# A change to a kernel

A Trainium2 kernel in raw Bass. Each change is traced through the code before it is run; then its result is given, and at the end why.

## The inputs

From the reference program:

~~~python
D_MODEL = 1024
BATCH = 1
SEQ = 1024
DEPTH = 1
DEC_BATCH = 1
DEC_SEQ = 32
PAST_LEN = 128
CHUNK = 64
D_POOL = 512
N_POOL_GROUPS = 4
POOL_GROUP = D_POOL // N_POOL_GROUPS
POOL_WINDOWS = (2, 4, 8, 16)
POOL_HIST = max(POOL_WINDOWS) - 1
D_CONV = 512
CONV_WIDTH = 31
CONV_HIST = CONV_WIDTH - 1
N_EXPERT_GROUPS = 4
EXPERTS_PER_GROUP = 8
TOP_K_INNER = 2
D_EXPERT = 256
IN_COLS = D_POOL + 2 * D_CONV + 2 * D_MODEL
RMS_EPS = 1e-6
LN_EPS = 1e-5
kernel_name = "gated_pool_conformer_hiermoe_stream"
_drawn_inputs = setup_inputs
def setup_inputs(seed: int = 0) -> dict:
    key = jax.random.key(seed)
    ks = jax.random.split(key, 24)
    n = lambda k, s, sc: jax.random.normal(k, s, jnp.float32) * sc
    G, E, F = N_EXPERT_GROUPS, EXPERTS_PER_GROUP, D_EXPERT
    return {
        'x_prompt': n(ks[0], (BATCH, SEQ, D_MODEL), 1.0),
        'x_sample': n(ks[1], (DEC_BATCH, DEC_SEQ, D_MODEL), 1.0),
        'state_pool': n(ks[2], (DEPTH, DEC_BATCH, POOL_HIST, D_POOL), 1.0),
        'state_conv': n(ks[3], (DEPTH, DEC_BATCH, CONV_HIST, D_CONV), 0.5),
        'g_mix': 1.0 + n(ks[4], (DEPTH, D_MODEL), 0.05),
        'w_in': n(ks[5], (DEPTH, D_MODEL, IN_COLS), D_MODEL ** -0.5),
        'w_pool_grp': n(ks[6], (DEPTH, N_POOL_GROUPS, POOL_GROUP, POOL_GROUP), POOL_GROUP ** -0.5),
        'pool_scale': 1.0 + n(ks[7], (DEPTH, D_POOL), 0.1),
        'w_pool_out': n(ks[8], (DEPTH, D_POOL, D_MODEL), D_POOL ** -0.5),
        'w_dw': n(ks[9], (DEPTH, CONV_WIDTH, D_CONV), CONV_WIDTH ** -0.5),
        'b_dw': n(ks[10], (DEPTH, D_CONV), 0.02),
        'ln_g': 1.0 + n(ks[11], (DEPTH, D_CONV), 0.05),
        'ln_b': n(ks[12], (DEPTH, D_CONV), 0.02),
        'w_conv_out': n(ks[13], (DEPTH, D_CONV, D_MODEL), D_CONV ** -0.5),
        'w_out': n(ks[14], (DEPTH, D_MODEL, D_MODEL), D_MODEL ** -0.5),
        'g_ffn': 1.0 + n(ks[15], (DEPTH, D_MODEL), 0.05),
        'w_rg': n(ks[16], (DEPTH, D_MODEL, G), D_MODEL ** -0.5),
        'b_rg': n(ks[17], (DEPTH, G), 0.01),
        'w_re': n(ks[18], (DEPTH, D_MODEL, G * E), D_MODEL ** -0.5),
        'b_re': n(ks[19], (DEPTH, G * E), 0.01),
        'w_gate': n(ks[20], (DEPTH, G, E, D_MODEL, F), D_MODEL ** -0.5),
        'w_up': n(ks[21], (DEPTH, G, E, D_MODEL, F), D_MODEL ** -0.5),
        'w_down': n(ks[22], (DEPTH, G, E, F, D_MODEL), F ** -0.5),
        'g_final': 1.0 + n(ks[23], (D_MODEL,), 0.05),
    }
def setup_inputs(seed=0):
    import zlib
    import numpy as np
    out = dict(_drawn_inputs(seed))
    spreads = {}
    factors = {'ln_b': 4.574, 'b_re': 3.455, 'b_rg': 5.94}
    for name, (base, spread) in spreads.items():
        noise = np.random.default_rng([zlib.crc32(name.encode()), seed]).standard_normal(out[name].shape)
        drawn = base * np.exp(spread * noise) if base else spread * noise
        out[name] = __import__('jax').numpy.asarray(drawn.astype(out[name].dtype))
    for name, factor in factors.items():
        out[name] = (out[name] * factor).astype(out[name].dtype)
    return out
~~~

## The kernel

This version passes the check below. Parts that the changes do not touch are left out, as marked.

~~~python
from contextlib import ExitStack
import concourse.bass as bass
from concourse import mybir
ACT = mybir.ActivationFunctionType
ALU = mybir.AluOpType
AX = mybir.AxisListType
F32 = mybir.dt.float32
F32R = mybir.dt.float32r
BF16 = mybir.dt.bfloat16
U32 = mybir.dt.uint32
I32 = mybir.dt.int32
P = 128
D = 1024
KD = D // P
SEQ = 1024
DEC = 32
LN_W = 272
T = SEQ + DEC
TILES = (T + P - 1) // P
LAST = T - (TILES - 1) * P
# ... lines 21 to 25 left out
GR = D_POOL // P
# ... lines 27 to 33 left out
E = 8
GE = G * E
F = 256
KF = F // P
NR = G + GE
CAP = 104
# ... lines 40 to 47 stand in the diff
WIDE = max(b - a for a, b in BATCHES)
RMS_EPS = 1e-6
LN_EPS = 1e-5
def build(nc, I, O):
    with ExitStack() as ctx:
        def sem(name):
            return ctx.enter_context(nc.semaphore(name))
# ... lines 55 to 60 left out
        def at(name, shape, dt, offset):
            return nc.alloc_sbuf_tensor_at(name, shape, dt, offset=offset)
# ... lines 63 to 67 left out
        HT = KD * T
        r_h = region((2 * HT + P - DEC) * 4)
        r_m = region(max(KD * T, TILES * D) * 4)
        r_uv = region(GR * (UW + VW) * 4)
        r_yp = region(2 * GR * T * 4)
        r_w = region(6 * KD * P * 4)
        r_s = region(2 * T * 4)
        r_wo = region(KD * P * 4)
        hT = at("hT", [P, 2 * HT + P - DEC], F32R, r_h)
# ... lines 77 to 81 left out
        U = at("U", [P, GR, UW], F32, r_m)
        C = at("C", [P, GR, CWID], F32, r_uv)
        V = at("V", [P, GR, VW], F32, r_uv + GR * UW * 4)
        xs = at("xs", [P, XS, D], F32, r_yp)
        xn = at("xn", [P, XN, D], F32, r_yp + XS * D * 4)
        g_mix_b = at("g_mix_b", [P, D], F32, r_yp + (XS + XN) * D * 4)
        squares = at("squares", [P, D], F32, r_s)
        first_root = at("first_root", [P, 1], F32, r_s + 2 * D * 4)
        r_x = r_m + 30304
        W_AT = [(r_w + s * 4096, r_w + 12288 + s * 4096) for s in range(3)] + [(r_x, r_s + 4096)]
        w_raw = [at(f"w_raw{s}", [P, KD, P], F32, a) for s, (a, b) in enumerate(W_AT)]
        w_lo = [at(f"w_lo{s}", [P, KD, P], F32R, a) for s, (a, b) in enumerate(W_AT)]
        w_hi = [at(f"w_hi{s}", [P, KD, P], F32R, b) for s, (a, b) in enumerate(W_AT)]
# ... lines 95 to 103 left out
        d_hi = at("d_hi", [P, GR, T], F32R, r_yp)
        d_lo = at("d_lo", [P, GR, T], F32R, r_yp + GR * T * 4)
        y_hi = at("y_hi", [P, GR, T], F32R, r_yp)
        y_lo = at("y_lo", [P, GR, T], F32R, r_yp + GR * T * 4)
# ... lines 108 to 110 left out
        x1 = at("x1", [P, TILES, D], F32, r_m)
        S = at("S", [P, 2, T], F32, r_s)
# ... lines 113 to 115 left out
        xr = at("xr", [P, 2, 512], F32, r_s)
        WO_AT = [[r_yp + q * 2 * T * 4 for q in range(4)], [r_uv + q * 8192 for q in range(4)]]
        wo_raw = [[at(f"wo_raw{h}{q}", [P, 2, 512], F32, o) for q, o in enumerate(WO_AT[h])] for h in range(2)]
        wo_lo = [[at(f"wo_lo{h}{q}", [P, 2, 512], F32R, o) for q, o in enumerate(WO_AT[h])] for h in range(2)]
        wo_hi = [[at(f"wo_hi{h}{q}", [P, 2, 512], F32R, o + 4096) for q, o in enumerate(WO_AT[h])] for h in range(2)]
        Gc = [at(f"Gc{j}", [P, T], F32, r_yp + (2 + j) * T * 4) for j in range(6)] + [S[:, 0, :], S[:, 1, :]]
        conv_out = at("conv_out", [32, 2, D_CONV], F32, r_s + T * 4)
# ... lines 123 to 132 left out
        h2 = at("h2", [P, 2, D], F32, r_w)
        h2T = at("h2T", [P, 2, KD, P], F32, r_w + 8192)
        g_ffn_b = at("g_ffn_b", [P, D], F32, r_w + 16384)
        w_r = at("w_r", [P, KD, NR], F32, r_w + 20480)
        b_r = at("b_r", [P, NR], F32, r_w + 21632)
        L = at("L", [P, TILES, NR], F32, r_w + 21792)
        squares2 = at("squares2", [P, D], F32, r_s + 4096)
        cur = [r_wo]
        def const(name, shape, dt=F32, start=None):
            if start is not None:
                cur[0] = start
            n = 2 if dt is BF16 else 4
# ... lines 145 to 164 left out
        m1 = const("m1", N9, start=r_s + 8192)
# ... lines 166 to 168 left out
        assert cur[0] <= r_s + 8448
        tg = const("tg", [P, WIDE, G], start=r_w + 23104)
# ... lines 171 to 177 left out
        assert cur[0] <= r_w + 24576
        Ek = const("Ek", [P, 2, TILES, GE], start=r_yp + 28320)
        A = const("A", [P, TILES, GE], BF16)
        tmp = const("tmp", [P, 2, WIDE, GE])
        assert cur[0] <= r_yp + 32768
        slot_f = const("slot_f", [P, CAP], start=r_yp + 32768)
# ... lines 184 to 189 left out
        ge8 = const("ge8", [P, PASSES - 1])
        assert cur[0] <= r_yp + 33792
        slot_rows = const("slot_rows", [P, 2, TILES, 2, GE], BF16, start=r_uv + 32768)
        assert cur[0] <= r_yp
        w_off = [r_yp, r_h, r_h + 24576, r_uv]
        wgu = [at(f"wgu{u}", [P, 2, KD, F], F32, w_off[u]) for u in range(WB)]
# ... lines 196 to 207 stand in the diff
        AT_hi = at("AT_hi", [P, KF, P], F32R, r_w + 2048)
        AT_lo = at("AT_lo", [P, KF, P], F32R, r_w + 3072)
        wdn_hi = [at("wdn_hi0", [P, D], F32R, r_w + 20480), at("wdn_hi1", [P, D], F32R, r_w + 12288)]
        end_hi = [at(f"end_hi{c}", [P, D], F32R, r_h + 49152 + c * 4096) for c in range(KF)]
        wdn_lo = [at(f"wdn_lo{u}", [P, KF, D], F32R, w_off[u] + 16384) for u in range(WB)]
        yy = at("yy", [P, TILES, 2, D], F32, r_uv)
        assert r_uv + TILES * 2 * D * 4 <= r_w + 24576
        wts = const("wts", [P, TILES, 2], start=r_h + 65536)
        g_idx = const("g_idx", [P, GE])
        wrap = const("wrap", [P, GE])
        found = const("found", [P, GE])
        s_idx = const("s_idx", [P, GE])
        g_now = const("g_now", [P, 4], U32)
# ... lines 221 to 227 stand in the diff
        YK = nc.dram_tensor("YK", (2 * T, D), F32, kind="Internal").ap()
        ps = ctx.enter_context(nc.psum_tensor("ps", [P, 8, 512], F32))
        s_const = sem("s_const")
        s_x = [sem(f"s_x{b}") for b in range(XS)]
        s_w = [sem(f"s_w{q}") for q in range(4)]
        s_grpw = sem("s_grpw")
# ... lines 234 to 306 left out
        s_ek = sem("s_ek")
        s_lo = sem("s_lo")
        s_np = sem("s_np")
        s_where = sem("s_where")
        s_rows = sem("s_rows")
        s_prep = sem("s_prep")
# ... lines 313 to 319 stand in the diff
        s_athi = sem("s_athi")
        s_dnhi = sem("s_dnhi")
        s_dnlo = sem("s_dnlo")
        s_down = sem("s_down")
        s_yA = sem("s_yA")
        s_yD = sem("s_yD")
        s_gc = sem("s_gc")
        s_f1 = sem("s_f1")
        s_gfin = sem("s_gfin")
# ... lines 329 to 333 left out
        s_ps = sem("s_ps")
        s_fa = sem("s_fa")
        s_fo = sem("s_fo")
        s_tri = sem("s_tri")
        s_ct = sem("s_ct")
        s_wl = [sem(f"s_wl{u}") for u in range(WB)]
# ... lines 340 to 345 stand in the diff
        s_yy = [sem(f"s_yy{t}") for t in range(TILES)]
        w_in_v = I["w_in"][0].rearrange("(k p) m -> p k m", p=P)
        xp = I["x_prompt"][0]
        block = ctx.enter_context(nc.Block())
        def x_rows(t):
            return (xp[t * P:(t + 1) * P, :], P) if t < TILES - 1 else (I["x_sample"][0], LAST)
        def wait(eng, s, v):
            if not isinstance(v, int) or v > 0:
                eng.wait_ge(s, v)
# ... lines 355 to 363 left out
        def rounds(eng, one):
            one(0)
            eng.wait_ge(s_np, 1)
            n = eng.value_load(np_i[0:1, 0:1], min_val=1, max_val=PASSES)
            with eng.If(n > 1):
                with eng.Fori(1, n) as p:
                    one(p)
# ... lines 371 to 376 stand in the diff
            if a < SEQ:
                e = min(b, SEQ)
                out.append((0, hist + a, e - a))
            if b > SEQ:
                s = max(a, SEQ)
                out.append((s - a, 2 * hist + s, b - s))
# ... lines 383 to 387 left out
        GATE_C = GATE_P + D
# ... lines 389 to 397 left out
        AT_PANEL = {p: m for m, p in enumerate(PANELS)}
# ... lines 399 to 407 left out
        EV_A = {p: i + 1 for i, p in enumerate(ev_A)}
        EV_D = {p: i + 1 for i, p in enumerate(ev_D)}
# ... lines 410 to 432 left out
        w_po_v = I["w_pool_out"][0].rearrange("(k p) m -> p k m", p=P)
        w_co_v = I["w_conv_out"][0].rearrange("(k p) m -> p k m", p=P)
        w_out_v = I["w_out"][0].rearrange("(k p) m -> p k m", p=P)
# ... lines 436 to 439 left out
            return KD - 1 + next(c + 1 for c in range(CHUNKS) if t < M_TILES[c][1] or c == CHUNKS - 1)
        TAIL = [TILES - 1] + list(range(TILES - 1))
        LN_PIECES = [(a, min(LN_W, CWID - a)) for a in range(0, CWID, LN_W)]
        ADDED = [t for t in TAIL if t not in SUMMED]
        def total(t, n):
# ... lines 445 to 456 stand in the diff
        def _(sp):
            def panel_load(m):
                s, K = slot_of(m), depth(m)
                if m > FIRST:
                    sp.wait_ge(s_mm, mm_count(slot_before(m), 2))
# ... lines 462 to 464 left out
            def residual_load(n):
                h, t = divmod(n, TILES)
                src, rows = x_rows(t)
                sp.dma_start(xr[0:rows, n % 2, :], src[:, h * 512:(h + 1) * 512]).then_inc(s_xr[n % 2], 16)
            for t in range(TILES):
                src, n = x_rows(t)
                if t >= XS:
                    sp.wait_ge(s_xn, t - XS + 1)
                sp.dma_start(xs[0:n, t % XS, :], src).then_inc(s_x[t % XS], 16)
                if t == 0:
                    sp.dma_start(g_mix_b[:], I["g_mix"][0].partition_broadcast(P)).then_inc(s_const, 16)
                if t in (2, 3, 4):
                    panel_load(t - 2)
                if t == 5:
                    for q, v in enumerate(("b_dw", "ln_g", "ln_b", "pool_scale")):
                        sp.dma_start(vec_in[q * GR:(q + 1) * GR, :],
                                     I[v][0].rearrange("(g p) -> g p", p=P)).then_inc(s_hist, 16)
                    sp.dma_start(hist_in[:, 2, :], I["w_dw"][0]).then_inc(s_hist, 16)
                    sp.dma_start(hist_in[0:PH, 0, :], I["state_pool"][0, 0]).then_inc(s_hist, 16)
                    sp.dma_start(hist_in[0:HIST, 1, :], I["state_conv"][0, 0]).then_inc(s_hist, 16)
                if t == 6:
                    panel_load(3)
            sp.dma_start(grp_raw[:], I["w_pool_grp"][0].rearrange("g c d -> c g d")).then_inc(s_grpw, 16)
# ... lines 488 to 512 left out
            sp.dma_start(g_ffn_b[:], I["g_ffn"][0].partition_broadcast(P)).then_inc(s_rc, 16)
            sp.dma_start(g_col[:], I["g_ffn"][0].rearrange("(p c) -> p c", p=P)).then_inc(s_rc, 16)
            sp.dma_start(w_r[:, :, 0:G], I["w_rg"][0].rearrange("(p c) g -> p c g", p=P)).then_inc(s_rc, 16)
            sp.dma_start(w_r[:, :, G:NR], I["w_re"][0].rearrange("(p c) g -> p c g", p=P)).then_inc(s_rc, 16)
            sp.dma_start(b_r[:, 0:G], I["b_rg"][0].partition_broadcast(P)).then_inc(s_rc, 16)
            sp.dma_start(b_r[:, G:NR], I["b_re"][0].partition_broadcast(P)).then_inc(s_rc, 16)
# ... lines 519 to 525 left out
            def store(i, t):
                n = P if t < TILES - 1 else LAST
                dst = O["y_prompt"][0, t * P:(t + 1) * P, :] if t < TILES - 1 else O["y_sample"][0]
                sp.wait_ge(s_fo, i + 1)
                sp.dma_start(dst, x1[0:n, t, :]).then_inc(s_out, 16)
            gate_v = I["w_gate"][0].rearrange("g e (p c) f -> (g e) p c f", p=P)
# ... lines 532 to 541 stand in the diff
                           7: ((2, 0),), 8: ((2, 1),)}
            for n in range(2 * TILES):
                h, t = divmod(n, TILES)
                if n >= 2:
                    sp.wait_ge(s_res, n - 1)
                    residual_load(n)
                if h == 1 and t >= 2:
                    h2_store(t - 2)
                    for e, part in EARLY_LOADS[t]:
                        sp.wait_ge(s_o, TILES + 3 * e)
                        load(e, 0, e, part)
            h2_store(TILES - 2)
            load(2, 0, 2, 2)
            h2_store(TILES - 1)
            sp.wait_ge(s_o, 2 * TILES)
# ... lines 557 to 563 stand in the diff
            sp.wait_ge(s_np, 1)
            n_pass = sp.value_load(np_i[0:1, 0:1], min_val=1, max_val=PASSES)
            with sp.If(n_pass > 1):
                with sp.Fori(1, n_pass) as p:
# ... lines 568 to 573 stand in the diff
                n = P if t < TILES - 1 else LAST
                sp.dma_start(yy[0:n, t], YK.rearrange("(t k) d -> t k d", k=2)[t * P:t * P + n]).then_inc(s_yy[t], 16)
            for i, t in enumerate(TAIL):
                store(i, t)
            sp.wait_ge(s_out, 16 * TILES)
            sp.wait_ge(s_tail, 64)
        @block.gpsimd
        def _(pool):
# ... lines 582 to 619 left out
            for h in range(2):
                pool.wait_ge(s_res, (h + 1) * TILES)
                cols = slice(h * 512, (h + 1) * 512)
# ... lines 623 to 629 left out
            pool.wait_ge(s_ct, 1)
            g_bound = pool.alloc_register("g_bound")
            s_bound = pool.alloc_register("s_bound")
            def gather(p, i, u):
                pool.wait_ge(s_gc, p * GE + i * WB + u + 1)
                pool.reg_add(g_bound, pool.zero_reg, T - 1)
# ... lines 636 to 641 stand in the diff
                pool.wait_ge(s_yD, it + 1)
                pool.reg_add(s_bound, pool.zero_reg, 2 * T - 1)
                pool.indirect_dma_start(out=YK, out_offset=bass.IndirectOffsetOnAxis(ap=s_now[0:CAP, u:u + 1], axis=0),
                                        in_=Y[u][0:CAP, :], in_offset=None,
# ... lines 646 to 661 stand in the diff
        def _(act):
            def h_hi_copy(t):
                n = P if t < TILES - 1 else LAST
                act.wait_ge(s_xT, t + 1)
                for q in range(2):
                    a = act.activation(h_hi[:, 4 * q:4 * q + 4, t * P:t * P + n], turned(t, q, n), ACT.Copy)
                a.then_inc(s_hhi, 1)
            def split_hi(m):
                s, K = slot_of(m), depth(m)
                act.wait_ge(s_w[s], 16 * load_count(m))
                act.activation(w_hi[s][:, 0:K], w_raw[s][:, 0:K], ACT.Copy).then_inc(s_whi, 1)
            def grow(dst, row, m, c, hist, func):
                act.wait_ge(s_mm, mm_count(m, c))
                for (a, pos, w) in runs(c, hist):
                    op = act.activation(dst[:, row, pos:pos + w], ps[:, bank_of(m, c), a:a + w], func)
# ... lines 677 to 679 left out
            for t in range(TILES):
# ... lines 681 to 687 left out
                act.activation(rstd[0:n, t:t + 1], sumsq[0:n, t:t + 1], ACT.Sqrt, scale=1.0 / D, bias=eps_rms[0:n, :]).then_inc(s_std, 1)
                if t == 6:
                    act.wait_ge(s_ident, 2)
                    grow(V, 0, 0, 0, HIST, ACT.Copy)
                if t == 8:
                    grow(U, GR - 1, 2, 0, PH, ACT.Copy)
                    grow(V, 0, 0, 1, HIST, ACT.Copy)
# ... lines 695 to 703 left out
            act.activation(grp_hi[:], grp_raw[:], ACT.Copy).then_inc(s_grphi, 1)
            grow(U, GR - 1, 2, 1, PH, ACT.Copy)
            grow(V, 0, 0, 2, HIST, ACT.Sigmoid)
            grow(U, GR - 1, 2, 2, PH, ACT.Copy)
            def diff_hi(n):
                g = GR - 1 - n
                act.wait_ge(s_diff, n + 1)
                act.activation(d_hi[:, g, :], diff[:], ACT.Copy).then_inc(s_dhi, 1)
            def group_hi(i):
                g, c = GRP[i]
                act.wait_ge(s_grp, i + 1)
                act.activation(y_hi[:, g, c * CH:(c + 1) * CH], ps[:, 6 + i % 2, 0:CH], ACT.Copy,
                               scale=vecs[:, SCALE + g:SCALE + g + 1]).then_inc(s_yhi, 1)
            def gate(m, c, dst):
                act.wait_ge(s_mm, mm_count(m, c))
                act.activation(dst[:, c * CH:(c + 1) * CH], ps[:, bank_of(m, c), 0:CH], ACT.Sigmoid).then_inc(s_evA, 1)
            def evict(m, c):
# ... lines 721 to 723 left out
                elif kind == "u":
                    grow(U, j, m, c, PH, ACT.Copy)
# ... lines 726 to 735 left out
            def ln_square(p):
                a, w = LN_PIECES[p]
                act.wait_ge(s_cen, p + 1)
                wait(act, s_var, p)
                act.activation(ln_sq[:, :, 0:w], C[:, :, a:a + w], ACT.Square).then_inc(s_csq, 1)
            def ln_root(p):
                w = LN_PIECES[p][1]
                act.wait_ge(s_var, p + 1)
                wait(act, s_norm, p)
# ... lines 745 to 754 left out
            def m_hi(j):
                act.wait_ge(s_madd, 3 * (j + 1))
                act.activation(m_parts[:, 0, j], by_tile(j, 0, TILES - 1), ACT.Copy)
                act.activation(m_parts_end[:, 0, j], M[:, j, FULL:T], ACT.Copy).then_inc(s_mhi, 1)
            def wo_split_hi(h, q):
                act.wait_ge(s_wo[h][q], 16)
                act.activation(wo_hi[h][q][:], wo_raw[h][q][:], ACT.Copy).then_inc(s_wohi, 1)
# ... lines 762 to 807 left out
            for c in range(CHUNKS):
                act.wait_ge(s_madd, 3 * (KD - 1) + c + 1)
                a, b = M_TILES[c]
                op = act.activation(m_parts[:, 0, KD - 1, a:b], by_tile(KD - 1, a, b), ACT.Copy)
                if c == CHUNKS - 1:
                    op = act.activation(m_parts_end[:, 0, KD - 1], M[:, KD - 1, FULL:T], ACT.Copy)
# ... lines 814 to 818 left out
            def h2_turned(t):
                n = P if t < TILES - 1 else LAST
                act.wait_ge(s_h2T, t + 1)
                wait(act, s_lg, t - 1)
                for q in range(2):
                    src = ps[:, 4 + q, :].rearrange("p (k t) -> p k t", k=4)[:, :, 0:n]
                    a = act.activation(h2T[:, t % 2, 4 * q:4 * q + 4, 0:n], src, ACT.Copy)
                a.then_inc(s_h2c, 1)
            def rows_low(q):
                lo, hi = BATCHES[q]
                for k in range(2):
                    act.wait_ge(s_ek, 2 * q + k + 1)
                    act.activation(slot_rows[:, k, lo:hi, 1], Ek[:, k, lo:hi], ACT.Copy, scale=row_lo[:]).then_inc(s_lo, 1)
            for t in range(TILES):
# ... lines 833 to 836 left out
                wait(act, s_sq2, t)
                act.activation(squares2[0:n, :], x1[0:n, t, :], ACT.Square, accum_out=sumsq[0:n, t:t + 1]).then_inc(s_sq2, 1)
                act.wait_ge(s_sq2, t + 1)
                act.activation(rstd[0:n, t:t + 1], sumsq[0:n, t:t + 1], ACT.Sqrt, scale=1.0 / D,
                               bias=eps_rms[0:n, :]).then_inc(s_std2, 1)
                if t < TILES - 1:
                    h2_turned(t)
# ... lines 844 to 856 stand in the diff
                act.activation(dg[:], dg[:], ACT.Exp).then_inc(s_re, 1)
                act.wait_ge(s_ra, 2)
# ... lines 859 to 866 stand in the diff
                wait(act, s_down, it)
                act.activation(AT_hi[:, :, 0:CAP], act_turned(u), ACT.Copy).then_inc(s_athi, 1)
            def y_out(it, u, uses):
                act.wait_ge(s_down, it + 1)
                wait(act, s_ys[u], 16 * uses)
                act.activation(Y[u][0:CAP, 0:512], ps[0:CAP, 4 + 2 * (u % 2), :], ACT.Copy).then_inc(s_yA, 1)
            def down_hi(p, i, u, halves):
                act.wait_ge(s_wn[u], 16 * (p * (GE // WB) + i + 1))
                for c in range(KF):
                    op = act.activation(halves[c][:], wdn[u][:, c, :], ACT.Copy)
                op.then_inc(s_dnhi, 1)
            def step(p, i, u):
                it = p * GE + i * WB + u
                b = u % 2
# ... lines 881 to 909 stand in the diff
            act.activation(sumsq[:, 0:1], eps_rms[:], ACT.Sqrt).then_inc(s_yend, 1)
            for i, t in enumerate(TAIL):
                n = P if t < TILES - 1 else LAST
                if t in SUMMED:
                    act.wait_ge(s_ps, SUMMED.index(t) + 1)
                else:
                    act.wait_ge(s_fa, ADDED.index(t) + 1)
                wait(act, s_fq, i - 1)
                act.activation(sq3[0:n, i % 2, :], total(t, n), ACT.Square, accum_out=sumsq[0:n, t:t + 1]).then_inc(s_fq, 1)
                act.wait_ge(s_fq, i + 1)
                act.activation(rstd[0:n, t:t + 1], sumsq[0:n, t:t + 1], ACT.Sqrt, scale=1.0 / D,
                               bias=eps_rms[0:n, :]).then_inc(s_fs, 1)
        @block.vector
        def _(dve):
            def h_lo_split(t):
                n = P if t < TILES - 1 else LAST
                dve.wait_ge(s_hhi, t + 1)
                for q in range(2):
                    d = dve.tensor_tensor(h_lo[:, 4 * q:4 * q + 4, t * P:t * P + n], turned(t, q, n),
                                          h_hi[:, 4 * q:4 * q + 4, t * P:t * P + n].bitcast(F32), ALU.subtract)
                d.then_inc(s_hlo, 1)
            def split_lo(m):
                s, K = slot_of(m), depth(m)
                dve.wait_ge(s_whi, m + 1)
                dve.tensor_tensor(w_lo[s][:, 0:K], w_raw[s][:, 0:K], w_hi[s][:, 0:K].bitcast(F32),
                                  ALU.subtract).then_inc(s_wlo, 1)
# ... lines 936 to 953 left out
            dve.tensor_tensor(grp_lo[:], grp_raw[:], grp_hi[:].bitcast(F32), ALU.subtract).then_inc(s_grplo, 1)
# ... lines 955 to 1003 left out
            def pool_group(m):
# ... lines 1005 to 1007 left out
                src = U[:, g, :]
                for k in range(g + 1):
                    lag, lo = 1 << k, (2 << k) - 1
                    link(dve.tensor_tensor(win[:, k % 2, lo:UW], src[:, lo:UW], src[:, lo - lag:UW - lag], ALU.add))
                    src = win[:, k % 2, :]
                dve.tensor_tensor(diff[:, 0:w - 1], src[:, PH:PH + w - 1], inv_cnt[:, 0:w - 1], ALU.mult).then_inc(s_pool, 1)
                pooled[0] += 1
                dve.scalar_tensor_tensor(out=diff[:, w - 1:SEQ], in0=src[:, PH + w - 1:PH + SEQ], scalar=1.0 / w,
                                         in1=U[:, g, PH + w - 1:PH + SEQ], op0=ALU.mult, op1=ALU.subtract)
                dve.wait_ge(s_pool, pooled[0])
                dve.tensor_tensor(diff[:, 0:w - 1], diff[:, 0:w - 1], U[:, g, PH:PH + w - 1], ALU.subtract)
                dve.scalar_tensor_tensor(out=diff[:, SEQ:T], in0=src[:, UW - DEC:UW], scalar=1.0 / w,
                                         in1=U[:, g, UW - DEC:UW], op0=ALU.mult, op1=ALU.subtract).then_inc(s_diff, 1)
            def diff_lo(n):
# ... lines 1022 to 1024 left out
                dve.tensor_tensor(d_lo[:, g, :], diff[:], d_hi[:, g, :].bitcast(F32), ALU.subtract).then_inc(s_dlo, 1)
            def group_lo(i):
                g, c = GRP[i]
                dve.wait_ge(s_yhi, i + 1)
                dve.scalar_tensor_tensor(out=y_lo[:, g, c * CH:(c + 1) * CH], in0=ps[:, 6 + i % 2, 0:CH],
                                         scalar=vecs[:, SCALE + g:SCALE + g + 1],
                                         in1=y_hi[:, g, c * CH:(c + 1) * CH].bitcast(F32),
                                         op0=ALU.mult, op1=ALU.subtract).then_inc(s_ylo, 1)
# ... lines 1033 to 1054 left out
            def m_lo(j):
                dve.wait_ge(s_mhi, j + 1)
                dve.tensor_tensor(m_parts[:, 1, j], by_tile(j, 0, TILES - 1), m_parts[:, 0, j].bitcast(F32), ALU.subtract)
                dve.tensor_tensor(m_parts_end[:, 1, j], M[:, j, FULL:T], m_parts_end[:, 0, j].bitcast(F32),
                                  ALU.subtract).then_inc(s_mlo, 1)
            def wo_split_lo(h, q):
                dve.wait_ge(s_wohi, 4 * h + q + 1)
                dve.tensor_tensor(wo_lo[h][q][:], wo_raw[h][q][:], wo_hi[h][q][:].bitcast(F32), ALU.subtract).then_inc(s_wolo, 1)
            def wide(ap, w):
                return ap.unsqueeze(1).to_broadcast((P, GR, w))
            def ln_centre(p):
                a, w = LN_PIECES[p]
                dve.wait_ge(s_mean, p + 1)
                dve.tensor_tensor(C[:, :, a:a + w], C[:, :, a:a + w], wide(ps[:, 6, 0:w], w), ALU.subtract).then_inc(s_cen, 1)
# ... lines 1069 to 1074 left out
            def swish_split(p):
# ... lines 1076 to 1080 left out
                dve.tensor_tensor(a_lo[:, :, a:e], C[:, :, a:e], a_hi[:, :, a:e].bitcast(F32), ALU.subtract).then_inc(s_alo, 1)
# ... lines 1082 to 1160 left out
            for c in range(CHUNKS):
                dve.wait_ge(s_mhi, KD + c)
                a, b = M_TILES[c]
                op = dve.tensor_tensor(m_parts[:, 1, KD - 1, a:b], by_tile(KD - 1, a, b),
                                       m_parts[:, 0, KD - 1, a:b].bitcast(F32), ALU.subtract)
                if c == CHUNKS - 1:
                    op = dve.tensor_tensor(m_parts_end[:, 1, KD - 1], M[:, KD - 1, FULL:T],
                                           m_parts_end[:, 0, KD - 1].bitcast(F32), ALU.subtract)
# ... lines 1169 to 1173 left out
            def h2_tile(t):
                dve.wait_ge(s_rs2, t + 1)
                wait(dve, s_h2st[t % 2], 16 * (t // 2))
# ... lines 1177 to 1194 left out
            def choose(q):
# ... lines 1196 to 1208 left out
                def in_group(part, out):
                    return dve.tensor_tensor(out.rearrange("p t (g e) -> p t g e", g=G),
                                             ogb.unsqueeze(3).to_broadcast((P, nb, G, E)),
                                             part.unsqueeze(2).to_broadcast((P, nb, G, E)), ALU.mult)
# ... lines 1213 to 1266 left out
            for q in range(2):
                src = ps[:, 4 + q, :].rearrange("p (k t) -> p k t", k=4)[:, :, 0:LAST]
                d = dve.tensor_copy(h2T[:, (TILES - 1) % 2, 4 * q:4 * q + 4, 0:LAST], src)
# ... lines 1270 to 1274 left out
            def passes_and_weights():
                dve.tensor_tensor(dg[:], L[:, :, 0:G], b3(gmax[:], G), ALU.subtract).then_inc(s_ra, 1)
                dve.tensor_tensor(ex[:], m2[:], m1[:], ALU.subtract).then_inc(s_ra, 1)
# ... lines 1278 to 1281 left out
                dve.tensor_scalar(np_i[:], np_f[:], 1.0, None, ALU.add).then_inc(s_np, 1)
                dve.wait_ge(s_re, 2)
                chain(dve.tensor_reduce(zsum[:], dg[:], AX.X, ALU.add))
                chain(dve.tensor_scalar(den[:], ex[:], 1.0, None, ALU.add))
                chain(dve.tensor_tensor(den[:], den[:], zsum[:], ALU.mult))
                chain(dve.reciprocal(wts[:, :, 0], den[:]))
# ... lines 1288 to 1298 stand in the diff
            def g_column(e, u):
                dve.tensor_copy(g_now[0:CAP, u:u + 1], column(g_idx, e)).then_inc(s_gc, 1)
            def y_out(it, u, uses, e):
                dve.wait_ge(s_down, it + 1)
                wait(dve, s_ys[u], 16 * uses)
                dve.tensor_copy(s_now[0:CAP, u:u + 1], column(s_idx, e))
                dve.tensor_copy(Y[u][0:CAP, 512:1024], ps[0:CAP, 5 + 2 * (u % 2), :]).then_inc(s_yD, 1)
            def down_lo(it, u, halves):
                dve.wait_ge(s_dnhi, it + 1)
                for c in range(KF):
                    op = dve.tensor_tensor(wdn_lo[u][:, c, :], wdn[u][:, c, :], halves[c][:].bitcast(F32), ALU.subtract)
                op.then_inc(s_dnlo, 1)
            def step(p, i, u):
                it = p * GE + i * WB + u
                b = u % 2
                if not (isinstance(i, int) and i == GE // WB - 1):
                    g_column(i * WB + u + WB, u)
                if last(i, u):
                    down_lo(it, u, end_hi)
                dve.wait_ge(s_sg, it + 1)
                wait(dve, s_tact, it)
# ... lines 1320 to 1337 stand in the diff
                    step_no[0] += 1
                    op.then_inc(s_prep, 1)
                    dve.wait_ge(s_prep, p * PREP + step_no[0])
                if not isinstance(p, int):
                    for k in range(2):
                        placed(k, 0, TILES).then_inc(s_where, 1)
                dve.wait_ge(s_rows, p + 1)
                slots = ps[0:CAP, FIND_BANK if isinstance(p, int) else FIND_AGAIN, 0:4 * GE]
                parts = slots.rearrange("p (h e) -> p e h", h=4)
                prep(dve.tensor_reduce(found[0:CAP, 0:WB], parts[:, 0:WB, :], AX.X, ALU.add))
                dve.tensor_scalar(g_now[0:CAP, 0:WB], found[0:CAP, 0:WB], -1.0, TOP, ALU.mult, ALU.add).then_inc(s_gc, WB)
                prep(dve.tensor_reduce(found[0:CAP, WB:GE], parts[:, WB:GE, :], AX.X, ALU.add))
                prep(dve.tensor_scalar(g_idx[0:CAP], found[0:CAP], -1.0, TOP, ALU.mult, ALU.add))
                prep(dve.tensor_scalar(s_idx[0:CAP], found[0:CAP], -2.0, 2.0 * TOP, ALU.mult, ALU.add))
                prep(dve.tensor_reduce(wrap[0:CAP], slots[:, 2 * GE:4 * GE].rearrange("p (h e) -> p e h", h=2), AX.X, ALU.add))
                prep(dve.scalar_tensor_tensor(out=s_idx[0:CAP], in0=wrap[0:CAP], scalar=0.0, in1=s_idx[0:CAP],
                                              op0=ALU.is_gt, op1=ALU.add))
# ... lines 1355 to 1369 stand in the diff
                y_out(p * GE + GE - 1, WB - 1, (p + 1) * (GE // WB) - 1, GE - 1)
            rounds(dve, one)
            for q, t in enumerate(SUMMED):
                for k in range(2):
                    dve.tensor_scalar(w_diag[:, q, k, :], ident[:], wts[:, t, k:k + 1], None, ALU.mult).then_inc(s_wd, 1)
            def rows_of(t):
                return P if t < TILES - 1 else LAST
            def add_expert(t, k, s_done):
# ... lines 1378 to 1385 left out
            def finish(t):
# ... lines 1387 to 1390 left out
                dve.scalar_tensor_tensor(out=x1[0:n, t, :], in0=total(t, n), scalar=rstd[0:n, t:t + 1],
                                         in1=g_fin_b[0:n, :], op0=ALU.mult, op1=ALU.mult).then_inc(s_fo, 1)
            dve.wait_ge(s_gfin, 16)
# ... lines 1394 to 1407 left out
        def _(pe):
            def product(m, c, hi, lo):
                s, K = slot_of(m), depth(m)
                for k in range(K):
                    for q, (a, r) in enumerate(((w_hi, hi), (w_hi, lo), (w_lo, hi))):
# ... lines 1413 to 1465 left out
            def tails(src, n, starts):
                for q in range(2):
                    for g in range(GR):
                        op = pe.transpose(ps[0:n, 6 + q, g * P:(g + 1) * P], src[:, g, starts[q]:starts[q] + n], ident[:])
                op.then_inc(s_sT, 1)
            def grouped(i):
# ... lines 1472 to 1481 left out
                for q, (a, r) in enumerate(((grp_hi, d_hi), (grp_hi, d_lo), (grp_lo, d_hi))):
                    op = pe.matmul(ps[:, 6 + i % 2, 0:CH], a[:, g, :], r[:, g, c * CH:(c + 1) * CH], start=(q == 0), stop=(q == 2))
                op.then_inc(s_grp, 1)
            def ln_sum(src, bank, p, s_done):
                w = LN_PIECES[p][1]
                for g in range(GR):
                    op = pe.matmul(ps[:, bank, 0:w], ln_mean[:], src(g), start=(g == 0), stop=(g == GR - 1))
                op.then_inc(s_done, 1)
            def mean(p):
# ... lines 1491 to 1494 left out
                wait(pe, s_cen, p)
                ln_sum(lambda g: C[:, g, a:a + w], 6, p, s_mean)
            def variance(p):
                w = LN_PIECES[p][1]
                pe.wait_ge(s_csq, p + 1)
                wait(pe, s_lstd, p)
# ... lines 1501 to 1530 left out
            def h2_turn(t):
                n = P if t < TILES - 1 else LAST
                pe.wait_ge(s_res, TILES + t + 1)
                wait(pe, s_h2c, t)
# ... lines 1535 to 1538 left out
            def logits(t):
# ... lines 1540 to 1546 left out
                wait(pe, s_lrow, t)
# ... lines 1548 to 1578 left out
            def out_part(n, ks):
                h, t = divmod(n, TILES)
                for k in ks:
# ... lines 1582 to 1588 left out
                    for q, (a, w) in enumerate(((hi, wo_hi), (lo, wo_hi), (hi, wo_lo))):
# ... lines 1590 to 1628 left out
            def x_turn(it, u, quarter):
                pe.wait_ge(s_xg[u], 16 * (quarter + 1))
                wait(pe, s_xtA, it)
                wait(pe, s_xtD, it)
# ... lines 1633 to 1635 left out
                m.then_inc(s_tx, 1)
# ... lines 1637 to 1642 left out
            def down(it, u, halves):
                b = u % 2
                pe.wait_ge(s_act, it + 1)
                wait(pe, s_yA, it - 1)
                wait(pe, s_yD, it - 1)
                pe.wait_ge(s_dnlo, it + 1)
                for h in range(2):
                    cols = slice(h * 512, (h + 1) * 512)
                    for c in range(KF):
                        for q, (a, w) in enumerate(((AT_hi, halves[c][:, cols]), (AT_lo, halves[c][:, cols]),
# ... lines 1653 to 1655 left out
                m.then_inc(s_down, 1)
            def step(p, i, u):
                it = p * GE + i * WB + u
                b = u % 2
                both = ps[:, 2 + b, :].rearrange("p (h f) -> p h f", h=2)
                if isinstance(i, int) and i == 0 and u == 0:
                    pe.wait_ge(s_prep, (p + 1) * PREP)
# ... lines 1663 to 1679 stand in the diff
                    down(it - 1, (u - 1) % WB, wdn_hi)
                act_turn(it, u)
            def one(p):
                if isinstance(p, int):
                    keep_running(0, 14)
                else:
                    wait(pe, s_yA, p * GE)
# ... lines 1687 to 1716 left out
_INS = ['x_prompt', 'x_sample', 'state_pool', 'state_conv', 'g_mix', 'w_in', 'w_pool_grp', 'pool_scale',
        'w_pool_out', 'w_dw', 'b_dw', 'ln_g', 'ln_b', 'w_conv_out', 'w_out', 'g_ffn', 'w_rg', 'b_rg', 'w_re',
        'b_re', 'w_gate', 'w_up', 'w_down', 'g_final']
_OUTS = [('y_prompt', (1, SEQ, D)), ('y_sample', (1, DEC, D)), ('new_pool_prompt', (1, 1, PH, D_POOL)),
# ... lines 1721 to 1737 left out
~~~

## The check

Each version is built for the chip and then run in the instruction-level simulator with its race detector on. The run must end, and the outputs must be finite and agree with the reference within bounds. A version can fail by a data race, a semaphore race, a deadlock, NaN or inf, wrong values, a read of memory that it has not written, or a refusal by the build. The simulator fills memory that was never written with NaN and refuses most reads of bytes that still belong to an earlier tile.

## Change 1, to the kernel above

~~~diff
--- before.py
+++ after.py
@@ -40,8 +40,10 @@
 PASSES = (T + CAP - 1) // CAP
 TOP = 2048.0
 WB = 4
-PAIRS = 3
-WHOLE = KD - 2 * PAIRS
+WHOLE = 0
+PIECES = [slice(c, min(c + 2, KD)) for c in range(WHOLE, KD, 2)]
+PAIRS = len(PIECES)
+AHEAD = 2
 SUMMED = (0, 2, 4, 6)
 EARLY = 6
 BATCHES = ((0, EARLY), (EARLY, TILES))
@@ -196,12 +198,12 @@
         wdn = [at(f"wdn{u}", [P, KF, D], F32, w_off[u] + 16384) for u in range(WB)]
         X = at("X", [P, 4, D], F32, r_h + 49152)
         Y = [at(f"Y{u}", [P, D], F32, o) for u, o in enumerate((r_uv + 24576, r_uv + 28672, r_s + 4352, r_wo))]
-        XT = at("XT", [P, WHOLE, P], F32, r_yp + 24576)
         XT_hi = at("XT_hi", [P, KD - WHOLE, P], F32R, r_yp + 24576 + WHOLE * P * 4)
         XT_lo = at("XT_lo", [P, KD - WHOLE, P], F32R, r_yp + 24576 + KD * P * 4)
         assert 24576 + (2 * KD - WHOLE) * P * 4 <= 32768
         wgu_lo = [at(f"wgu_lo{u}", [P, 2, KD, F], F32R, w_off[u]) for u in range(WB)]
-        wgu_hi = [at(f"wgu_hi{j}", [P, 2, 2, F], F32R, (r_w + 4096, r_w + 8192, r_s)[j]) for j in range(PAIRS)]
+        wgu_hi = [at(f"wgu_hi{j}", [P, 2, 2, F], F32R, (r_w + 4096, r_w + 8192, r_s, r_w + 16384)[j])[:, :, 0:PIECES[j].stop - PIECES[j].start]
+                  for j in range(PAIRS)]
         where = at("where", [P, 2, TILES, CAP], BF16, r_yp + 24576)
         sg = at("sg", [P, F], F32, r_w)
         act_out = at("act_out", [P, F], F32, r_w + 1024)
@@ -221,7 +223,7 @@
         s_now = const("s_now", [P, WB], U32)
         np_i = const("np_i", [P, 1], I32)
         assert cur[0] <= r_m
-        g_fin_b = at("g_fin_b", [P, D], F32, r_w + 16384)
+        g_fin_b = at("g_fin_b", [P, D], F32, r_h + 61440)
         sq3 = at("sq3", [P, 2, D], F32, r_s)
         w_diag = at("w_diag", [P, len(SUMMED), 2, P], F32, r_h + 57344)
         H2 = nc.dram_tensor("H2", (T, D), F32, kind="Internal").ap()
@@ -313,7 +315,6 @@
         s_tx = sem("s_tx")
         s_xtA = sem("s_xtA")
         s_xtD = sem("s_xtD")
-        s_gu = sem("s_gu")
         s_sg = sem("s_sg")
         s_act = sem("s_act")
         s_prod = sem("s_prod")
@@ -340,6 +341,8 @@
         s_wn = [sem(f"s_wn{u}") for u in range(WB)]
         s_gh = sem("s_gh")
         s_gl = sem("s_gl")
+        s_gp = sem("s_gp")
+        s_gl3 = sem("s_gl3")
         s_tact = sem("s_tact")
         s_xg = [sem(f"s_xg{u}") for u in range(4)]
         s_ys = [sem(f"s_ys{u}") for u in range(WB)]
@@ -371,6 +374,8 @@
             return n
         def last(i, u):
             return isinstance(i, int) and i == GE // WB - 1 and u == WB - 1
+        def ending(i, u):
+            return isinstance(i, int) and i == GE // WB - 1 and u >= WB - 2
         def runs(c, hist):
             a, b = c * CH, (c + 1) * CH
             out = []
@@ -445,12 +450,10 @@
             return ps[:, t:t + 2, :].rearrange("p h d -> p (h d)") if t in SUMMED else x1[0:n, t, :]
         def act_turned(u):
             return ps[:, 2 + u % 2, 0:KF * P].rearrange("p (c t) -> p c t", c=KF)[:, :, 0:CAP]
-        def pair(j):
-            return slice(WHOLE + 2 * j, WHOLE + 2 * j + 2)
         def split_chunks(rows=P):
             return ps[:, 0:2, :].rearrange("p b (c t) -> p (b c) t", c=4)[:, WHOLE:KD, 0:CAP]
         BIAS, LN_G, LN_B, SCALE = 0, GR, 2 * GR, 3 * GR
-        PREP = 10
+        PREP = 9
         RANK_BANK = (7, 3)
         FIND_BANK, FIND_AGAIN = 2, 4
         @block.sync
@@ -532,10 +535,10 @@
             up_v = I["w_up"][0].rearrange("g e (p c) f -> (g e) p c f", p=P)
             down_v = I["w_down"][0].rearrange("g e (p c) d -> (g e) p c d", p=P)
             def load(e, it, u, part=None):
-                parts = ((gate_v, wgu[u][:, 0], s_gu), (up_v, wgu[u][:, 1], s_gu), (down_v, wdn[u][:], s_down))
-                for src, dst, s_used in parts if part is None else parts[part:part + 1]:
+                parts = ((gate_v, wgu[u][:, 0], s_gp, PAIRS), (up_v, wgu[u][:, 1], s_gp, PAIRS), (down_v, wdn[u][:], s_down, 1))
+                for src, dst, s_used, each in parts if part is None else parts[part:part + 1]:
                     if part is None:
-                        wait(sp, s_used, it - WB + 1)
+                        wait(sp, s_used, (it - WB + 1) * each)
                     s1 = src[e] if isinstance(e, int) else src[bass.ds(e, 1)].rearrange("a p k f -> (a p) k f")
                     sp.dma_start(dst, s1).then_inc(s_wn[u] if src is down_v else s_wl[u], 16)
             EARLY_LOADS = {2: ((0, 0),), 3: ((0, 1),), 4: ((0, 2), (1, 0)), 5: ((1, 1),), 6: ((1, 2),),
@@ -557,7 +560,6 @@
             for part in range(3):
                 load(WB - 1, 0, WB - 1, part)
             sp.wait_ge(s_xg[0], 16)
-            sp.dma_start(g_fin_b[:], I["g_final"].partition_broadcast(P)).then_inc(s_gfin, 16)
             with sp.Fori(1, GE // WB) as i:
                 for u in range(WB):
                     load(i * WB + u, i * WB + u, u)
@@ -568,6 +570,8 @@
                     with sp.Fori(0, GE // WB) as i:
                         for u in range(WB):
                             load(i * WB + u, p * GE + i * WB + u, u)
+            sp.wait_ge(s_tx, n_pass * GE)
+            sp.dma_start(g_fin_b[:], I["g_final"].partition_broadcast(P)).then_inc(s_gfin, 16)
             for u in range(WB):
                 sp.wait_ge(s_ys[u], n_pass * (16 * (GE // WB)))
             for t in TAIL:
@@ -636,6 +640,10 @@
                 pool.indirect_dma_start(out=X[0:CAP, u, :], out_offset=None, in_=H2,
                                         in_offset=bass.IndirectOffsetOnAxis(ap=g_now[0:CAP, u:u + 1], axis=0),
                                         bounds_check=g_bound, oob_is_err=False).then_inc(s_xg[u], 16)
+            def last_lo(it, u):
+                pool.wait_ge(s_gh, (it + 1) * PAIRS)
+                pool.tensor_tensor(wgu_lo[u][:, :, PIECES[-1], :], wgu[u][:, :, PIECES[-1], :],
+                                   wgu_hi[-1][:].bitcast(F32), ALU.subtract).then_inc(s_gl3, 1)
             def scatter(p, i, u):
                 it = p * GE + i * WB + u
                 pool.wait_ge(s_yA, it + 1)
@@ -646,16 +654,21 @@
                                         bounds_check=s_bound, oob_is_err=False).then_inc(s_ys[u], 16)
             def ahead(p, i, u):
                 gather(p, i + 1, u)
+                last_lo(p * GE + i * WB + u + 1, (u + 1) % WB)
                 scatter(p, i, u)
             def one(p):
                 for u in range(WB):
                     gather(p, 0, u)
+                    if u == 0:
+                        last_lo(p * GE, 0)
                 for u in range(WB):
                     ahead(p, 0, u)
                 with pool.Fori(1, GE // WB - 1) as i:
                     for u in range(WB):
                         ahead(p, i, u)
                 for u in range(WB):
+                    if not last(GE // WB - 1, u):
+                        last_lo(p * GE + GE - WB + u + 1, u + 1)
                     scatter(p, GE // WB - 1, u)
             rounds(pool, one)
         @block.scalar
@@ -844,13 +857,15 @@
             act.wait_ge(s_xg8, 2)
             act.wait_ge(s_rs2, TILES)
             act.activation(h2[0:LAST, 0, :], h2[0:LAST, 0, :], ACT.Copy, scale=rstd[0:LAST, TILES - 1:TILES]).then_inc(s_h2e, 1)
-            def gate_hi(u, loads, j):
+            def gate_hi(it, u, loads, j):
                 act.wait_ge(s_wl[u], 32 * loads)
-                act.activation(wgu_hi[j][:], wgu[u][:, :, pair(j), :], ACT.Copy).then_inc(s_gh, 1)
+                wait(act, s_gp, (it - 1) * PAIRS + j + 1)
+                act.activation(wgu_hi[j][:], wgu[u][:, :, PIECES[j], :], ACT.Copy).then_inc(s_gh, 1)
             act.wait_ge(s_h2st[1], 16 * (TILES // 2))
             act.wait_ge(s_lg, TILES)
             for j in range(PAIRS):
-                gate_hi(0, 1, j)
+                act.wait_ge(s_wl[0], 32)
+                act.activation(wgu_hi[j][:], wgu[0][:, :, PIECES[j], :], ACT.Copy).then_inc(s_gh, 1)
             rows_low(1)
             def exponentials():
                 act.wait_ge(s_ra, 1)
@@ -859,8 +874,7 @@
                 act.activation(ex[:], ex[:], ACT.Exp).then_inc(s_re, 1)
             def x_turned(it):
                 act.wait_ge(s_tx, it + 1)
-                wait(act, s_gu, it)
-                act.activation(XT[:, :, 0:CAP], ps[:, 0, :].rearrange("p (c t) -> p c t", c=4)[:, 0:WHOLE, 0:CAP], ACT.Copy)
+                wait(act, s_gp, it * PAIRS)
                 act.activation(XT_hi[:, :, 0:CAP], split_chunks(), ACT.Copy).then_inc(s_xtA, 1)
             def at_hi(u, it):
                 act.wait_ge(s_tact, it + 1)
@@ -881,29 +895,31 @@
                 if last(i, u):
                     act.wait_ge(s_tx, it + 1)
                     down_hi(p, i, u, end_hi)
-                act.wait_ge(s_gu, it + 1)
+                act.wait_ge(s_gp, (it + 1) * PAIRS)
                 wait(act, s_prod, it)
                 act.activation(sg[0:CAP, :], ps[0:CAP, 2 + b, 0:F], ACT.Silu).then_inc(s_sg, 1)
-                nu, nloads = (u + 1) % WB, p * (GE // WB) + i + (u + 1) // WB + 1
                 if not last(i, u):
-                    gate_hi(nu, nloads, 0)
                     x_turned(it + 1)
-                    gate_hi(nu, nloads, 1)
+                    for j in range(AHEAD, PAIRS):
+                        gate_hi(it + 1, (u + 1) % WB, p * (GE // WB) + i + (u + 1) // WB + 1, j)
                 if not (isinstance(i, int) and i == 0 and u == 0):
                     y_out(it - 1, (u - 1) % WB, p * (GE // WB) + i + (u - 1) // WB)
                 at_hi(u, it)
                 if not last(i, u):
-                    for j in range(2, PAIRS):
-                        gate_hi(nu, nloads, j)
                     wait(act, s_down, it)
                     down_hi(p, i, u, wdn_hi)
+                if not ending(i, u):
+                    for j in range(AHEAD):
+                        gate_hi(it + 2, (u + 2) % WB, p * (GE // WB) + i + (u + 2) // WB + 1, j)
             def one(p):
                 if not isinstance(p, int):
                     for j in range(PAIRS):
-                        gate_hi(0, p * (GE // WB) + 1, j)
+                        gate_hi(p * GE, 0, p * (GE // WB) + 1, j)
                 x_turned(p * GE)
                 if isinstance(p, int):
                     exponentials()
+                for j in range(AHEAD):
+                    gate_hi(p * GE + 1, 1, p * (GE // WB) + 1, j)
                 groups(act, step, p)
                 y_out(p * GE + GE - 1, WB - 1, (p + 1) * (GE // WB) - 1)
             rounds(act, one)
@@ -1288,11 +1304,11 @@
                 chain(dve.tensor_tensor(wts[:, :, 1], wts[:, :, 0], ex[:], ALU.mult))
             def gate_lo(it, u, j):
                 dve.wait_ge(s_gh, it * PAIRS + j + 1)
-                dve.tensor_tensor(wgu_lo[u][:, :, pair(j), :], wgu[u][:, :, pair(j), :], wgu_hi[j][:].bitcast(F32),
+                dve.tensor_tensor(wgu_lo[u][:, :, PIECES[j], :], wgu[u][:, :, PIECES[j], :], wgu_hi[j][:].bitcast(F32),
                                   ALU.subtract).then_inc(s_gl, 1)
             def x_turned(it):
                 dve.wait_ge(s_xtA, it + 1)
-                wait(dve, s_gu, it)
+                wait(dve, s_gp, it * PAIRS)
                 dve.tensor_tensor(XT_lo[:, :, 0:CAP], split_chunks(), XT_hi[:, :, 0:CAP].bitcast(F32), ALU.subtract).then_inc(s_xtD, 1)
             def column(ap, e):
                 return ap[0:CAP, e:e + 1] if isinstance(e, int) else ap[0:CAP, bass.ds(e, 1)]
@@ -1320,18 +1336,19 @@
                 dve.tensor_tensor(act_out[0:CAP, :], sg[0:CAP, :], ps[0:CAP, 2 + b, F:2 * F], ALU.mult).then_inc(s_prod, 1)
                 nu = (u + 1) % WB
                 if not last(i, u):
-                    gate_lo(it + 1, nu, 0)
                     x_turned(it + 1)
-                    gate_lo(it + 1, nu, 1)
+                    for j in range(AHEAD, PAIRS - 1):
+                        gate_lo(it + 1, nu, j)
                 if not (isinstance(i, int) and i == 0 and u == 0):
                     y_out(it - 1, (u - 1) % WB, p * (GE // WB) + i + (u - 1) // WB, i * WB + u - 1)
                 dve.wait_ge(s_athi, it + 1)
                 dve.tensor_tensor(AT_lo[:, :, 0:CAP], act_turned(u), AT_hi[:, :, 0:CAP].bitcast(F32),
                                   ALU.subtract).then_inc(s_act, 1)
                 if not last(i, u):
-                    for j in range(2, PAIRS):
-                        gate_lo(it + 1, nu, j)
                     down_lo(it, u, wdn_hi)
+                if not ending(i, u):
+                    for j in range(AHEAD):
+                        gate_lo(it + 2, (u + 2) % WB, j)
             def one(p):
                 step_no = [0]
                 def prep(op):
@@ -1355,15 +1372,17 @@
                 prep(dve.tensor_scalar(rank[:], rank[:], -float(CAP), None, ALU.add))
                 if isinstance(p, int):
                     dve.wait_ge(s_cnt, 1)
-                for half in (XT[:], XT_hi[:].bitcast(F32), XT_lo[:].bitcast(F32)):
+                for half in (XT_hi[:].bitcast(F32), XT_lo[:].bitcast(F32)):
                     prep(dve.memset(half[:, :, CAP:P], 0.0))
                 if isinstance(p, int):
                     dve.wait_ge(s_h2st[0], 16 * ((TILES + 1) // 2))
                     for half in (AT_hi, AT_lo):
                         chain(dve.memset(half[:, :, CAP:P].bitcast(F32), 0.0))
-                for j in range(PAIRS):
+                for j in range(PAIRS - 1):
                     gate_lo(p * GE, 0, j)
                 x_turned(p * GE)
+                for j in range(AHEAD):
+                    gate_lo(p * GE + 1, 1, j)
                 if isinstance(p, int):
                     passes_and_weights()
                 groups(dve, step, p)
@@ -1663,17 +1682,17 @@
                 pe.wait_ge(s_xtA, it + 1)
                 wait(pe, s_act, it - 1)
                 pe.wait_ge(s_wl[u], 32 * (p * (GE // WB) + i + 1))
-                for c in range(WHOLE):
-                    pe.matmul(both, XT[:, c, :], wgu[u][:, :, c, :], start=(c == 0), stop=False)
                 pe.wait_ge(s_xtD, it + 1)
                 for j in range(PAIRS):
-                    pe.wait_ge(s_gl, it * PAIRS + j + 1)
-                    for k in range(2):
-                        c = WHOLE + 2 * j + k
+                    if j < PAIRS - 1:
+                        pe.wait_ge(s_gl, it * (PAIRS - 1) + j + 1)
+                    else:
+                        pe.wait_ge(s_gl3, it + 1)
+                    for k, c in enumerate(range(PIECES[j].start, PIECES[j].stop)):
                         for q, (a, w) in enumerate(((XT_hi, wgu_hi[j][:, :, k, :]), (XT_lo, wgu_hi[j][:, :, k, :]),
                                                     (XT_hi, wgu_lo[u][:, :, c, :]))):
-                            m = pe.matmul(both, a[:, c - WHOLE, :], w, start=False, stop=(c == KD - 1 and q == 2))
-                m.then_inc(s_gu, 1)
+                            m = pe.matmul(both, a[:, c - WHOLE, :], w, start=(c + q == 0), stop=(c == KD - 1 and q == 2))
+                    m.then_inc(s_gp, 1)
                 if not last(i, u):
                     x_turn(it + 1, (u + 1) % WB, p * (GE // WB) + i + (u + 1) // WB)
                 if not (isinstance(i, int) and i == 0 and u == 0):
~~~

### Trace

1. Hunks in order.
 - Constants: `WHOLE = 0`; PIECES is four slices (0:2, 2:4, 4:6, 6:8); PAIRS = 4; AHEAD = 2.
 - SBUF: XT is gone. XT_hi and XT_lo have 8 chunks each. A fourth `wgu_hi` sits at r_w+16384. `g_fin_b` moves to r_h+61440.
 - Semaphores: s_gu is gone; s_gp and s_gl3 are new.
 - Helpers: `ending` is new, `pair` goes, PREP goes from 10 to 9.
 - SP: the gate and up loads wait on s_gp with a factor PAIRS. The g_fin_b load moves behind `sp.wait_ge(s_tx, n_pass * GE)`.
 - Pool: `last_lo` subtracts the last piece and increments s_gl3.
 - ACT: `gate_hi` takes `it` and waits s_gp. Pieces 0 and 1 are made two experts ahead, with a prologue in `one`.
 - DVE: the same shift for `gate_lo`, pieces 0 to 2 only, with its own prologue; two memsets instead of three.
 - PE: only split products; s_gp is incremented once per piece.

2. Space. XT_hi is 8·128·4 = 4096 bytes at r_yp+24576, and XT_lo is 4096 bytes from 28672 to 32768. The assert gives 24576 + 16·512 = 32768, which holds. The old XT_lo, with 6 chunks, ended at 31744. The new one also covers 31744 to 32768, where `tmp` ends (Ek 28320 to 30624, A to 31200, tmp at 2·6·32·4 = 1536 bytes to 32736). The old XT_lo already overwrote Ek, A and part of tmp at the same point of the program. Every use of tmp is in left-out lines, so its remainder cannot be closed further.

3. `wgu_hi[3]` occupies r_w+16384 to 20480, between wdn_hi1 (12288 to 16384) and wdn_hi0 (from 20480). Its earlier owner is `g_ffn_b`. Could the first ACT copy overwrite it while it is still read? Before that copy ACT executes `act.wait_ge(s_xg8, 2)`, `act.wait_ge(s_h2st[1], 16 * (TILES // 2))` and `act.wait_ge(s_lg, TILES)`. The odd-tile stores up to tile 7 have landed by then, and s_xg8 appears to cover the last tile. The multiplications by g_ffn_b are in left-out lines, so this is likely closed but not fully shown.

4. `g_fin_b` at r_h+61440 to 65536 is exactly X[:, 3]; w_diag ends at 61440 and wts starts at 65536. x_turn increments s_tx once per expert, so `n_pass * GE` means every transpose has read X. Each gather into X[3] was awaited through s_xg by its x_turn. DVE reads the buffer after `dve.wait_ge(s_gfin, 16)`. This move is ordered.

5. PREP. The printed `prep` calls in `one` are: found twice, g_idx, s_idx, wrap, s_idx again, rank, which is 7, plus memsets. With three memsets the total is 10, with two it is 9. PE's `pe.wait_ge(s_prep, (p + 1) * PREP)` agrees.

6. Counts. ACT's s_gh is awaited as `it * PAIRS + j + 1`, and the order is it0 (0..3), it1 (0,1), it1 (2,3), it2 (0,1), and so on. DVE's s_gl has 3 per expert, and PE waits `it * (PAIRS - 1) + j + 1`. The order it0 (0,1,2), it1 (0,1), it1 (2) is monotone. At the end, it = 29 makes pieces 0 and 1 of 31, and `ending` stops u = 2 and 3. At it = 30 piece 2 of 31 follows. Pool: `last_lo(0, 0)`, then it + 1 at each `ahead`, then 29 to 31 in the tail, 32 in all, matching s_gl3. The counts close.

7. PE accumulation. `start=(c + q == 0)` is true only for c = 0, q = 0. `stop` is set at c = 7, q = 2. Each product takes 2·256 = 512 columns, one bank. Nothing is lost by removing the WHOLE loop that formerly set `start`.

8. Reuse of `wgu_hi[j]`. gate_hi for it waits `s_gp >= (it - 1) * PAIRS + j + 1`, which PE reaches after matmuls that themselves waited for s_gl or s_gl3. Both the reading subtraction and the matmuls of it − 1 are finished, so no race appears. For it = 1, j = 0 the value is 1.

9. Pool operand. `last_lo` works on SBUF only; the Trainium skill forbids GpSimd PSUM, and none is used here. It writes in place over wgu, as DVE's gate_lo does. It waits s_gh, which stands behind the load's s_wl wait on ACT.

10. Is the new prologue free of a cycle in pass 0? ACT's program in `one(0)`, in order, is: `x_turned(p * GE)`; `if isinstance(p, int): exponentials()`; then `for j in range(AHEAD): gate_hi(p * GE + 1, 1, ...)`. Before `rounds`, ACT has incremented s_gh four times, for expert 0.

11. DVE's program in `one(0)`, in order, is: gate_lo(0, 0, j) for j = 0, 1, 2, needing s_gh of 1, 2, 3; `x_turned(0)`, needing s_xtA of 1; then `for j in range(AHEAD): gate_lo(p * GE + 1, 1, j)`; and only then `passes_and_weights()`. The first ahead call executes `dve.wait_ge(s_gh, it * PAIRS + j + 1)` with it = 1, j = 0, so it needs s_gh >= 5.

12. Who supplies the fifth s_gh? Only ACT's `gate_hi(1, 1, ...)`, placed behind `exponentials()`. The first line of that function is `act.wait_ge(s_ra, 1)`. The printed increments of s_ra are the two opening operations of `passes_and_weights`: the dg subtraction and the ex subtraction. The waits of 1 before Exp of dg and 2 before Exp of ex match exactly those two, so an earlier increment elsewhere would break the passing code's ordering.

13. Each engine takes its own instruction stream in order, and the waits sit in those streams. The result is:
 - ACT stands at s_ra >= 1 with s_gh at 4.
 - DVE stands at s_gh >= 5 with s_ra at 0.
 - Neither can reach the other's increment.
 In the old code DVE made no request for expert 1 before passes_and_weights, and ACT ran exponentials after only expert 0's pieces, so the cycle is new.

14. Can another engine free it? PE can finish step 0's pieces (s_gl 3, s_gl3 from Pool after s_gh 4) and raise s_gp to 4, but ACT is not waiting on s_gp at this point. PE then needs products from ACT and DVE. Pool can issue gather(0, 1, 0), and then its `last_lo` for expert 1 waits for s_gh of 8. SP has further loads waiting on s_gp and s_down. `rounds` on the other engines waits for s_np, which passes_and_weights also provides. None of them increments s_gh or s_ra.

15. Weighing. The layout, counts and buffer reuse hold on the printed lines; the unprinted uses of tmp and g_ffn_b leave a small doubt. The cycle between ACT's `exponentials()` before its ahead pieces and DVE's ahead `gate_lo` before `passes_and_weights()` is certain on every schedule and is met in the first pass. The forecast is a hang there, with ACT on s_ra and DVE on s_gh.

Verdict before the run: it deadlocks (chance of passing: 3 in 100).

### Result

The version deadlocked.

~~~text
DeadlockException: Deadlock detected!
simulate(): machine quiescent with 23 timeline(s) still parked — deadlock:
  core 0 I-1605: parked on SemWait { wait: SyncWait { sync_type: semaphore, id: 182, ant_name: Some("s_ra"), wait_mode: sem_ge_imm, wait_value: Some(1), wait_reg: None }, receive_overhead_ns: 8 }
  core 0 I-4009: parked on SemWait { wait: SyncWait { sync_type: semaphore, id: 231, ant_name: Some("s_gh"), wait_mode: sem_ge_imm, wait_value: Some(5), wait_reg: None }, receive_overhead_ns: 7 }
[cut]
~~~

## Trying a fix

Steps 10 to 13 found this: I-1605 is ACT's `act.wait_ge(s_ra, 1)` in `exponentials()`, I-4009 is DVE's first ahead `gate_lo` asking s_gh for 5. The other parked timelines are cut. DVE must start `passes_and_weights()` before asking for expert 1, which keeps the passing kernel's order around the exponentials.

~~~diff
--- before.py
+++ after.py
@@ -1382,8 +1382,8 @@
                     gate_lo(p * GE, 0, j)
                 x_turned(p * GE)
+                if isinstance(p, int):
+                    passes_and_weights()
                 for j in range(AHEAD):
                     gate_lo(p * GE + 1, 1, j)
-                if isinstance(p, int):
-                    passes_and_weights()
                 groups(dve, step, p)
                 y_out(p * GE + GE - 1, WB - 1, (p + 1) * (GE // WB) - 1, GE - 1)
~~~

DVE now raises s_ra before it needs s_gh of 5. ACT finishes both Exp copies, then makes expert 1's pieces behind s_gp of 1 and 2, which need only expert 0's halves. The s_gl order and PREP of 9 stay as they were, and no buffer moves. The remaining risk is a race the hang hid, in accesses that stand behind the parked waits; the printed waits make that less likely than a pass. Chance of passing: 80 in 100.

The patched version passed the check.

The run confirms the patched order; the patched version was not run on a chip. The patch cures the fault: every wait stays, and the two-ahead pieces remain. It gives up DVE starting expert 1's subtractions before `passes_and_weights()`. The other place is ACT: its ahead loop could stand before `exponentials()`, since there `gate_hi` waits only for loads and for s_gp. That order was not run.

## Why change 1 failed

The rule comes from the code: two in-order programs each wait for an increment that stands later in the other. Before the change, DVE's requests ahead of the one-time block were covered, where they named ACT's semaphores, by increments that ACT issued before `exponentials()`: s_gh before `rounds`, and s_xtA in `x_turned(p * GE)`. The Trainium skill gives each engine its own instruction stream and names unsatisfiable semaphore waits as a cause of hangs, so a chip would hang too (not run).

The trace in hindsight. The forecast was right, and steps 10 to 13 decided it. Step 14 is false in "Pool can issue gather(0, 1, 0)": that gather waits s_gc for 0 + 1·4 + 0 + 1 = 5, while DVE has added only WB = 4; the fifth comes from `g_column` in DVE's `step`, behind the block. Pool stops in the gather, before the `last_lo` that waits s_gh 8. The verdict is untouched. Steps 2 and 3 left tmp and g_ffn_b open because their uses are left out; the patched version keeps both layouts and passes, so in the simulator they do no harm.

To carry over. When a software pipeline is moved a stage ahead on two engines, compare the order of the new prologue calls with the one-time blocks on each engine, and check that the two engines do not each wait for an increment that the other issues only after its own wait. A wait for an increment that stands behind another wait is safe as long as that other wait can be met without the first engine moving on.
